# A change to a kernel

A Trainium2 kernel in raw Bass. Each change is traced through the code before it is run; then its result is given, and at the end why.

## The inputs

From the reference program:

~~~python
D_MODEL = 1024
BATCH = 1
SEQ = 512
DEPTH = 1
MIX_WIDTH = D_MODEL
CONV_WIDTH = MIX_WIDTH // 2
CONV_GROUPS = 8
CONV_K = 3
MLSTM_HEADS = 4
MLSTM_V_DIM = (MIX_WIDTH - CONV_WIDTH) // MLSTM_HEADS
MLSTM_QK_DIM = MLSTM_V_DIM // 2
CHUNK = 128
D_FF = 2816
FFN_RESIDUAL_SCALE = 0.5
EPS = 1e-6
NEG_INF = -1e30
IN_SIZES = (CONV_WIDTH, CONV_WIDTH, CONV_WIDTH,
            MLSTM_HEADS * MLSTM_QK_DIM, MLSTM_HEADS * MLSTM_QK_DIM,
            MLSTM_HEADS * MLSTM_V_DIM, MLSTM_HEADS * MLSTM_V_DIM,
            2 * MLSTM_HEADS, 2 * MLSTM_HEADS)
W_IN_COLS = sum(IN_SIZES)
N_HEADS = 16
HEAD_DIM = D_MODEL // N_HEADS
D_ATTN = N_HEADS * HEAD_DIM
BLOCK_Q = 128
SB_SCALE = HEAD_DIM ** -0.5
POOL_WINDOWS = (2, 4, 8, 16)
N_POOL_GROUPS = len(POOL_WINDOWS)
D_POOL = D_MODEL
POOL_GROUP_DIM = D_POOL // N_POOL_GROUPS
SPLITS = (D_ATTN, D_ATTN, D_ATTN, D_ATTN, D_POOL, D_POOL, D_MODEL, D_MODEL)
IN_COLS = sum(SPLITS)
_drawn_inputs = setup_inputs
def setup_inputs(seed=0):
    out = dict(first_inputs(seed))
    for name, value in second_inputs(seed + 1).items():
        if name != "x":
            out[name + "_2"] = value
    return out
def setup_inputs(seed=0):
    import zlib
    import numpy as np
    out = dict(_drawn_inputs(seed))
    spreads = {}
    factors = {'conv_b': 4.475,
     'gate_i_bias': 8.0,
     'mlstm_norm': 3.189,
     'norm_ffn2_post': 3.614,
     'norm_gain_2': 8.0,
     'b_ada_2': 8.0,
     'pool_scale_2': 8.0}
    for name, (base, spread) in spreads.items():
        noise = np.random.default_rng([zlib.crc32(name.encode()), seed]).standard_normal(out[name].shape)
        drawn = base * np.exp(spread * noise) if base else spread * noise
        out[name] = __import__('jax').numpy.asarray(drawn.astype(out[name].dtype))
    for name, factor in factors.items():
        out[name] = (out[name] * factor).astype(out[name].dtype)
    return out
~~~

## The kernel

This version passes the check below. Parts that the changes do not touch are left out, as marked.

~~~python
import concourse.bass as bass
from concourse import mybir
from contextlib import ExitStack
fp32 = mybir.dt.float32
f32r = mybir.dt.float32r
bf16 = mybir.dt.bfloat16
ALU = mybir.AluOpType
ACT = mybir.ActivationFunctionType
AX = mybir.AxisListType
P = 128
T = 512
TB = T // P
D = 1024
KD = D // P
FF = 2816
KF = FF // P
# ... lines 17 to 22 left out
COLS = slice(0, T // 2), slice(T // 2, T)
HEADS = 4
DK = 64
DV = 128
# ... lines 27 to 31 left out
NFO = KF // 2
PLAIN = (2, 2)
SEVEN = tuple(NFO - n for n in PLAIN)
GATED = 4
PLAIN_AT, SEVEN_AT = (0, PLAIN[0]), (0, SEVEN[0], SEVEN[0] + SEVEN[1])
PRODS = 7
# ... lines 38 to 72 left out
        for step in during[k]:
# ... lines 74 to 78 left out
        for step in during[k]:
# ... lines 80 to 82 left out
MIX_OUT = (0, 2, 3, 1)
PRODUCTS = ("B11", "T1", "T2", "B22", "T3", "B21", "T4")
T_SUMS = {"T1": 1, "T2": 2, "T3": 3, "T4": 4}
S_READY = {"T1": 1, "B22": 2, "T3": 3, "T2": 4}
OPENS = ("B11", "T1", "B21")
# ... lines 88 to 93 stand in the diff
          7: [("Q", 1, 1), ("T", 0, 2), ("T", 0, 3), ("Q", 1, 2)], 9: [("Q", 1, 3)],
          10: [("PV", 0), ("T", 1, 0), ("T", 1, 1)], 13: [("T", 1, 2), ("T", 1, 3)]}
ATT_ACT = {0: [("v2",), ("Q", 0, 0), ("sum", 1), ("Q", 0, 1), ("hi", 0, 0), ("V",)], 1: [("Q", 0, 2)], 2: [("Q", 0, 3), ("gah",)],
# ... lines 97 to 107 left out
        self.engine, self.sem, self.base, self.n, self.i, self.per = engine, sem, 0, 0, None, 0
# ... lines 109 to 115 left out
        at = self.base + self.n
# ... lines 117 to 120 left out
def program(nc, a, out):
    with ExitStack() as ctx:
        keep = ctx
        def sb(name, shape, dt=fp32, where=None):
            return (where or keep).enter_context(nc.sbuf_tensor(name, shape, dt))
# ... lines 126 to 133 stand in the diff
        sq = sb("sq", [P, 2, T])
        rstd = sb("rstd", [P, T])
        r4 = sb("r4", [P, TB])
        acc = sb("acc", [P, T])
# ... lines 138 to 146 left out
        par = sb("par", [P, P])
# ... lines 148 to 155 left out
        h7 = sb("h7", [P, T])
        v4 = sb("v4", [P, TB])
        room = sb("room", [P, 24])
        with ExitStack() as phase:
            hid = sb("hid", [P, KF, T], where=phase)
            up1 = sb("up1", [P, 2, T // 2], where=phase)
            gate1 = sb("gate1", [P, 2, T // 2], where=phase)
            gate2 = sb("gate2", [P, 2, T // 2], where=phase)
            with ExitStack() as inner:
                ada_raw = sb("ada_raw", [P, 2, KD // 2, ADA], where=inner)
            with ExitStack() as inner:
# ... lines 167 to 176 stand in the diff
            sb("first_rows", [P, KD - 2, T], where=phase)
            last_up = sb("last_up", [P, T], where=phase)
        with ExitStack() as phase:
# ... lines 180 to 224 left out
        with ExitStack() as phase:
# ... lines 226 to 236 left out
                be = sb("be", [P, 2, T], where=inner)
# ... lines 238 to 247 left out
                p1 = sb("p1", [P, 2, T], where=inner)
            mg = sb("mg", [P, KD, T], where=phase)
            hsh = sb("hsh", [P, 3, KD // 2, T // 2], f32r, where=phase)
# ... lines 251 to 256 stand in the diff
        up_0, gate_0, gate_1 = (tile[:].rearrange("p (c t) -> p c t", c=2) for tile in (rstd, h7, acc))
        up_1 = last_up[:].rearrange("p (c t) -> p c t", c=2)
        ps = ctx.enter_context(nc.psum_tensor("ps", [P, 8, T], fp32))
# ... lines 260 to 274 left out
        gt_done = sem("gt_done")
        t_done, ah_done, a_ready = sem("t_done"), sem("ah_done"), sem("a_ready")
        silu_done, hid_ready = sem("silu_done"), sem("hid_ready")
        raw_block = {name: sem(f"raw_{name}") for name in ("B11", "B12", "B21", "B22")}
# ... lines 279 to 284 stand in the diff
        h6_done = sem("h6_done")
        ev_done, rs_done = sem("ev_done"), sem("rs_done")
        ada_in = [sem(f"ada_in{i}") for i in range(2)]
# ... lines 288 to 376 left out
        def by_pair(ap):
            return ap.rearrange("p (c t) -> p c t", c=2)
# ... lines 379 to 410 left out
        def ring_of(tiles, f, k):
            tile, at = tiles[(BASE_IN[f] + RING[k] // 2) % 2], RING[k] % 2 * SLOT // 2
            return tile[:, at:at + SLOT // 2].rearrange("p (k c) -> p k c", c=CB)
        def t4_of(f):
            return t4g[:] if f == 2 else t4[:]
        def weight_of(f, name):
# ... lines 417 to 422 stand in the diff
                return ah[:, low, COLS[name == "T2"]], al[:, low, COLS[name == "T2"]]
            if name in ("B21", "T4"):
                return ah[:, high, COLS[name == "T4"]], al[:, high, COLS[name == "T4"]]
            n = {"T1": 0, "T3": 1, "B22": 2}[name]
            return (hsh[:, n, :, :], hsl[:, n, :, :]) if f == 2 else (sh[:, n, :, :], sl[:, n, :, :])
# ... lines 428 to 430 left out
        def _(sp):
# ... lines 432 to 442 left out
            def ffn(base_in, w_in, base_out, w_out):
# ... lines 444 to 465 left out
                def pair_blocks(i):
# ... lines 467 to 469 left out
                    sp.wait_ge(p_lo, i * PRODS + (PRODS * n + 2))
# ... lines 471 to 473 left out
                    sp.wait_ge(p_lo, i * PRODS + (PRODS * n + 4))
                    block("B22", bass.ds(gate, CB))
                    sp.wait_ge(p_lo, i * PRODS + (PRODS * n + 6))
# ... lines 477 to 487 left out
                sp.wait_ge(p_lo, PRODS * last + 4)
                load(base_out, w_out[:, 0:2, :])
                sp.wait_ge(p_lo, PRODS * last + 6)
# ... lines 491 to 496 left out
                sp.wait_ge(lo_done, base_out + NFO - 2)
# ... lines 498 to 538 left out
            for c in range(1, GATED):
                n = SEVEN_AT[2] + c - 1
                sp.wait_ge(p_lo, PRODS * n + 2)
# ... lines 542 to 544 left out
                sp.wait_ge(p_lo, PRODS * n + 4)
                gated_block("B22", c)
                sp.wait_ge(p_lo, PRODS * n + 6)
                gated_block("B21", c)
            n = SEVEN_AT[2] + GATED - 1
            sp.wait_ge(p_lo, PRODS * n + 4)
            load(S_OUT, WHO[:, 0:2, :])
            sp.wait_ge(p_lo, PRODS * n + 6)
# ... lines 553 to 567 left out
        def _(pool):
# ... lines 569 to 592 left out
            def add_residual(stage):
                for h in range(2):
                    for q in range(1, 4):
                        c = PAIR[q]
                        pool.wait_ge(t_done, 8 * T_OF[stage] + 4 * h + q + 1)
                        nc.gpsimd.tensor_tensor(xT[:, c:c + 2, COLS[h]], by_pair(tt[:, q % 2, :]), xT[:, c:c + 2, COLS[h]],
# ... lines 599 to 604 stand in the diff
            add_residual(1)
            pool.wait_ge(slot_used, S_MIX + 2)
            nc.gpsimd.memset(ql[:].bitcast(fp32), 0.0)
# ... lines 608 to 613 left out
            for p in range(2):
                for u in range(4):
                    if p:
                        pool.wait_ge(E_done, u + 1)
# ... lines 618 to 623 stand in the diff
            with pool.Fori(1, 4) as i:
                for b in range(2):
                    pool.wait_ge(ada_step, i * 2 + (b - 1))
                    ada_load(pool.snap(i), b)
            for j in range(1, KD - 1, 2):
                k = ORDER[j]
                pool.wait_ge(t_done, 8 * T_OF[5] + j + 1)
                nc.gpsimd.tensor_tensor(xT[:, k, :], t_of(j), xT[:, k, :], ALU.add).then_inc(x_odd, 1)
# ... lines 632 to 639 left out
            for h in range(2):
                for q in range(1, 4 - h):
# ... lines 642 to 644 left out
                    nc.gpsimd.tensor_tensor(facc[:, h, :], fsq[:, 4 * h, :] if q == 1 else facc[:, h, :], fsq[:, 4 * h + q, :],
                                            ALU.add).then_inc(acc_step, 1)
                if h == 0:
                    pool.wait_ge(acc_step, ACC[7] + 3)
                    nc.gpsimd.tensor_tensor(fold[:, COLS[0]], facc[:, 0, COLS[0]], facc[:, 0, COLS[1]], ALU.add).then_inc(acc_step, 1)
        @block.scalar
        def _(act):
# ... lines 652 to 656 left out
            def hi(n, i=0):
# ... lines 658 to 661 left out
                nc.scalar.activation(wh[n % 2][:], raw[n % 2][:], ACT.Copy).then_inc(hi_done, 2 if n + 1 in AHEAD else 1)
# ... lines 663 to 686 left out
            def pre_norm(stage, pre, x_stage, shift=False):
                squares(stage, lambda j, k: act.wait_ge(*((x_ready, XB[x_stage] + j // 2 + 1) if j % 2 == 0 else (x_odd, XO[x_stage] + j // 2 + 1))))
                root(stage)
                for j, k in enumerate(ORDER):
                    act.wait_ge(t_done, 8 * T_OF[stage] + j + 1)
                    if shift:
                        nc.scalar.activation(ah[:, k, :], tt[:, j % 2, :], ACT.Identity, bias=mod[:, k:k + 1]).then_inc(ah_done, 1)
                    else:
                        nc.scalar.activation(ah[:, k, :], tt[:, j % 2, :], ACT.Copy).then_inc(ah_done, 1)
            def turned_hi(h, j):
# ... lines 697 to 700 left out
                nc.scalar.activation(ah[:, k, COLS[h]], x_turned(h, j), ACT.Copy, scale=pcol("norm_ffn1_pre", k)).then_inc(ah_done, 1)
# ... lines 702 to 705 left out
            def carry_over(stage, last, gain, x_stage, pre_gain):
                o, base = HALVED[stage], 8 * HALVED[stage]
                def squared(h, q):
# ... lines 709 to 711 left out
                    if h == 1 and q == 0:
                        nc.scalar.activation(target[:, 0, :], ps[:, 6, COLS[1]], ACT.Square)
                        act.wait_ge(h7_done, o + 1)
                        nc.scalar.activation(target[:, 1, :], h7[:, COLS[0]], ACT.Square).then_inc(sq_done, 1)
# ... lines 716 to 722 left out
                def spread_copy(h):
                    act.wait_ge(t_done, base + 4 * h + 1)
                    nc.scalar.activation(rstd[:, COLS[h]], ps[:, (7, 5)[h], COLS[0]], ACT.Copy).then_inc(rs_done, 1)
                def high(h, q):
                    act.wait_ge(*((x_ready, XB[x_stage] + h + 1) if q == 0 else (x_odd, XO[x_stage] + 3 * h + q)))
                    for k in ORDER[2 * q:2 * q + 2]:
                        nc.scalar.activation(ah[:, k, COLS[h]], xT[:, k, COLS[h]], ACT.Copy, scale=pcol(pre_gain, k)).then_inc(ah_done, 1)
                def next_square(h, q):
                    c = PAIR[q]
                    act.wait_ge(sum_done, NORM[stage] + h + 1)
                    nc.scalar.activation(by_pair(sq2_of(o, h)[:, q, :]), xT[:, c:c + 2, COLS[h]], ACT.Square).then_inc(sq_done, 1)
# ... lines 734 to 767 left out
            def ffn(f, stage, base_in, base_out, first):
                def unit(j, i=0):
                    act.wait_ge(hid_ready, i * 2 + (f * NFO + j + 1))
                    if j >= 2:
                        act.wait_ge(slot_used, i * 2 + (base_out + j - 1))
                    else:
                        act.wait_ge(p_used, PRODS * last + 3)
                    nc.scalar.activation(rh(j), hid[:, bass.ds(i * 4 + 2 * j, 2), :], ACT.Copy).then_inc(rhi_done, 1)
                first_pair = SEVEN_AT[f]
                last = first_pair + SEVEN[f] - 1
                def plain(i):
# ... lines 779 to 791 left out
                    act.wait_ge(gt_done, i + (PLAIN_AT[f] + 1))
                    nc.scalar.activation(sg, gt, ACT.Silu).then_inc(silu_done, 1)
                def high(k, i, n):
                    name = PRODUCTS[k]
# ... lines 796 to 798 left out
                        act.wait_ge(raw_block[name], i * 32 + 16 * (n + 1))
                    nc.scalar.activation(ring_of(wh, f, k), weight_of(f, name), ACT.Copy).then_inc(p_hi, 1)
                def moving_sum(target, source):
# ... lines 802 to 813 stand in the diff
                    half = slice(0, SLOT // 2), slice(SLOT // 2, SLOT)
                    def out_half(k):
                        tile, at = base_out % 2, half[k]
                        act.wait_ge(raw_full[tile], landed[base_out])
                        nc.scalar.activation(wh[tile][:, at], raw[tile][:, at], ACT.Copy).then_inc(hi_done if k else hi_front, 1)
                    if begin:
                        act.wait_ge(slot_used, base_out)
# ... lines 821 to 826 stand in the diff
                    if not begin:
# ... lines 828 to 840 stand in the diff
                        unit(1)
                    gate(0)
# ... lines 843 to 845 left out
                    else:
                        high(0, i, n + 1)
# ... lines 848 to 859 left out
                high(0, 0, first_pair)
                high(1, 0, first_pair)
                pair(0, 0, begin=True)
                pair(0, 1)
                with act.Fori(1, (SEVEN[f] - 1) // 2) as i:
                    pair(i, 0)
                    pair(i, 1)
                if SEVEN[f] % 2 == 0:
# ... lines 868 to 873 stand in the diff
                        hi(base_out + j + 2, i)
                        unit(j + 2, i)
                hi(base_out + 10)
                unit(10)
                first()
# ... lines 879 to 885 left out
            nc.scalar.activation(wh[0][:, FIRST], raw[0][:, FIRST], ACT.Copy).then_inc(hi_first, 1)
# ... lines 887 to 889 left out
            nc.scalar.activation(wh[0][:, OTHER], raw[0][:, OTHER], ACT.Copy).then_inc(hi_done, 1)
# ... lines 891 to 913 left out
            nc.scalar.activation(sc[:], par[:, col["c_2"]:col["c_2"] + KD], ACT.Silu).then_inc(sc_done, 1)
# ... lines 915 to 928 left out
            def mixer_step(kind, *step):
# ... lines 930 to 969 left out
                elif kind == "split":
                    unit = MIX_OUT[step[0]]
                    act.wait_ge(u_mm, 8)
                    act.wait_ge(*(evacuated[0, "bg"] if step[0] == 0 else (y_done, 2)))
                    nc.scalar.activation(yh[:, step[0], :, :], y_unit[unit], ACT.Copy).then_inc(rhi_done, 1)
# ... lines 975 to 995 left out
            nc.scalar.activation(ah[:, 0:2, :], y_unit[3], ACT.Copy).then_inc(rhi_done, 1)
            hi(S_MO + 1)
            act.wait_ge(*evacuated[1, "bg"])
            nc.scalar.activation(ah[:, 2:4, :], y_unit[1], ACT.Copy).then_inc(rhi_done, 1)
# ... lines 1000 to 1010 left out
            def att_step(step, r):
# ... lines 1012 to 1039 left out
                elif kind == "gah":
                    act.wait_ge(ga_done, r)
                    nc.scalar.activation(gah[:, r - 1:r, :] if isinstance(r, int) else gah[:, bass.ds(act.snap(r - 1), 1), :],
                                         ga[:].unsqueeze(1), ACT.Copy).then_inc(gah_done, 1)
# ... lines 1044 to 1270 left out
        def _(dve):
            chain = Chain(dve, dve_self)
            def lo(n, i=0):
                dve.wait_ge(hi_done, i * 2 + (n + 1))
                nc.vector.tensor_tensor(wl[n % 2][:], raw[n % 2][:], wh[n % 2][:].bitcast(fp32), ALU.subtract).then_inc(lo_done, 2 if n + 1 in AHEAD else 1)
            def lo_ahead(n):
                dve.wait_ge(ahead_hi, AHEAD[n])
                high, low = weights(n)
# ... lines 1279 to 1302 left out
            def pre_norm(stage, pre, gain, between, shift=False):
# ... lines 1304 to 1306 left out
                def scaled(j):
                    if j >= 2:
                        dve.wait_ge(a_ready, READY[pre] + j - 1)
                    k = ORDER[j]
                    nc.vector.scalar_tensor_tensor(tt[:, j % 2, :], xT[:, k, :], gain(k), ps[:, 7, :], ALU.mult, ALU.mult).then_inc(t_done, 1)
                scaled(0)
                for j, k in enumerate(ORDER):
# ... lines 1314 to 1316 left out
                    if shift:
                        nc.vector.scalar_tensor_tensor(al[:, k, :], tt[:, j % 2, :], mod[:, k:k + 1], ah[:, k, :].bitcast(fp32),
                                                       ALU.add, ALU.subtract).then_inc(a_ready, 1)
                    else:
                        nc.vector.tensor_tensor(al[:, k, :], tt[:, j % 2, :], ah[:, k, :].bitcast(fp32), ALU.subtract).then_inc(a_ready, 1)
# ... lines 1322 to 1329 left out
            def carry_over(stage, last, gain, x_stage, pre, pre_gain, early):
                o, base = HALVED[stage], 8 * HALVED[stage]
                def squares_added(h, q):
# ... lines 1333 to 1335 left out
                    nc.vector.tensor_tensor(acc[:], sq_of(o, h, 0) if q == 1 else acc[:], sq_of(o, h, q), ALU.add).then_inc(acc_step, 1)
                def normed(h, q):
# ... lines 1338 to 1345 left out
                    if n == 4:
                        nc.vector.tensor_tensor(target[:, 0, :], gained_of(o, 1, 6), spread, ALU.mult)
                        nc.vector.scalar_tensor_tensor(target[:, 1, :], h7[:, COLS[0]], pcol(gain, 7), spread, ALU.mult, ALU.mult).then_inc(t_done, 1)
# ... lines 1349 to 1351 left out
                def added(h):
                    c = PAIR[0]
                    dve.wait_ge(t_done, base + 4 * h + 1)
                    nc.vector.tensor_tensor(xT[:, c:c + 2, COLS[h]], by_pair(tt[:, 0, :]), xT[:, c:c + 2, COLS[h]], ALU.add).then_inc(x_ready, 1)
                def low(h, q):
# ... lines 1357 to 1361 left out
                def next_squares(h, step):
# ... lines 1363 to 1366 left out
                    else:
                        nc.vector.tensor_tensor(tile[:, 0, :], tile[:, 0, :], tile[:, 1, :], ALU.add).then_inc(acc_step, 1)
# ... lines 1369 to 1371 left out
                nc.vector.tensor_copy(h7[:, COLS[0]], ps[:, 7, COLS[1]]).then_inc(h7_done, 1)
# ... lines 1373 to 1403 left out
            def add_squares(stage):
                for j in range(1, 7):
                    dve.wait_ge(sq_done, 8 * stage + j + 1)
                    dve.wait_ge(*((sum_done, NORM[stage]) if j == 1 else (acc_step, ACC[stage] + j - 1)))
                    nc.vector.tensor_tensor(acc[:], sq[:, 0, :] if j == 1 else acc[:], sq[:, j % 2, :], ALU.add).then_inc(acc_step, 1)
            def post_norm(stage, o, last, gain, x_stage):
                add_squares(stage)
                variance(stage, 7)
                def scaled(j):
                    if j >= 4:
                        dve.wait_ge(*((x_ready, XB[x_stage] + j // 2 - 1) if j % 2 == 0 else (x_odd, XO[x_stage] + j // 2 - 1)))
                    k = ORDER[j]
                    dve.wait_ge(*((h6_done, 1) if j == 1 else whole(o, last, j)))
                    nc.vector.scalar_tensor_tensor(t_of(j), (h7[:], h6)[j] if j < 2 else ps[:, k, :], pcol(gain, k), rstd[:] if j else ps[:, 7, :],
                                                   ALU.mult, ALU.mult).then_inc(t_done, 1)
                def added(j):
                    k = ORDER[j]
                    dve.wait_ge(t_done, 8 * T_OF[stage] + j + 1)
                    if j == KD - 1:
                        dve.wait_ge(x_odd, XO[x_stage] + 3)
                    nc.vector.tensor_tensor(xT[:, k, :], t_of(j), xT[:, k, :], ALU.add).then_inc(x_odd if j % 2 else x_ready, 1)
                scaled(0)
                chain.link(nc.vector.tensor_copy(rstd[:], ps[:, 7, :]))
                for j in range(KD):
                    if j + 1 < KD:
                        scaled(j + 1)
                    if j % 2 == 0 or j == KD - 1:
# ... lines 1431 to 1437 stand in the diff
                first_pair = SEVEN_AT[f]
                last = first_pair + SEVEN[f] - 1
                def scaled_gate(i):
                    dve.wait_ge(slot_used, i * 2 + (base_in + 1))
                    bank = 6 if isinstance(i, int) and i == 0 else 0
                    nc.vector.tensor_tensor(gt, ps[:, bank:bank + 2, :], r2, ALU.mult).then_inc(gt_done, 1)
                def plain_hidden(i):
                    dve.wait_ge(silu_done, i + (PLAIN_AT[f] + 1))
                    dve.wait_ge(slot_used, i * 2 + (base_in + 2))
                    nc.vector.tensor_tensor(hid[:, bass.ds(i * 2, 2), :], sg, ps[:, 2:4, :], ALU.mult).then_inc(hid_ready, 1)
# ... lines 1448 to 1459 left out
                def low(k, i, n):
                    dve.wait_ge(p_hi, i * 2 * PRODS + (PRODS * n + k + 1))
                    nc.vector.tensor_tensor(ring_of(wl, f, k), weight_of(f, PRODUCTS[k]), ring_of(wh, f, k).bitcast(fp32), ALU.subtract).then_inc(p_lo, 1)
                def weight_sum(name, i, n, before=True):
                    if name == "T3" or before:
                        dve.wait_ge(p_lo, i * 2 * PRODS + (PRODS * n + {"T1": -2, "T2": -4, "T3": 2, "T4": 0}[name]))
                    for block in {"T1": ("B11", "B12"), "T2": ("B22",), "T3": (), "T4": ("B21",)}[name]:
                        dve.wait_ge(raw_block[block], i * 32 + 16 * (n + 1))
                    if name == "T4" or name == "T2":
                        dve.wait_ge(t_sum, i * 8 + (4 * n + (1 if name == "T2" else 2)))
# ... lines 1470 to 1472 left out
                def moving_low(low, high, source, n):
                    dve.wait_ge(s_hi, 4 * f + n)
                    nc.vector.tensor_tensor(low, source, high.bitcast(fp32), ALU.subtract).then_inc(s_ready, 1)
                def hidden(i, par, h):
                    n = first_pair + par
                    at = hid[:, bass.ds(i * 4 + 2 * (PLAIN[f] + par), 2), COLS[h]]
                    if h == 0:
                        dve.wait_ge(gate_silu, i * 4 + (2 * n + 1))
                        dve.wait_ge(joined, i * 6 + (3 * n + 3))
                        nc.vector.tensor_tensor(at, at, up1[:], ALU.mult).then_inc(half_done, 1)
                    else:
# ... lines 1484 to 1490 stand in the diff
                    part = nc.vector.tensor_tensor(wl[tile][:, at], raw[tile][:, at], wh[tile][:, at].bitcast(fp32), ALU.subtract)
                    if k:
                        part.then_inc(lo_done, 1)
                def pair(i, par, begin=False, end=False):
                    n = first_pair + par
# ... lines 1496 to 1505 stand in the diff
                        low(2, i, n)
                    else:
                        hidden(i, par - 1, 0)
                        low(2, i, n)
                        hidden(i, par - 1, 1)
                    weight_sum("T4", i, n, before=f > 0 or not begin)
                    low(3, i, n)
                    low(4, i, n)
                    low(5, i, n)
                    if not end:
                        weight_sum("T1", i, n + 1)
                    low(6, i, n)
                    if end:
# ... lines 1519 to 1535 stand in the diff
                    join(up1, BANK2)
                    if not end:
                        low(1, i, n + 1)
                        weight_sum("T3", i, n + 1)
                    else:
                        out_half(1)
                        hidden(i, par, 0)
                        hidden(i, par, 1)
# ... lines 1544 to 1546 left out
                nc.vector.tensor_tensor(x22, x21, x22, ALU.add).then_inc(s_sum, 1)
# ... lines 1548 to 1606 left out
            nc.vector.tensor_copy(par[:, 0:KD], ps[:, 7, 0:KD]).then_inc(gain_ready, 1)
            dve.wait_ge(gain_ready, 1)
            def first_lo(half, ready, done):
                dve.wait_ge(ready, 1)
                nc.vector.tensor_tensor(wl[0][:, half], raw[0][:, half], wh[0][:, half].bitcast(fp32), ALU.subtract).then_inc(done, 1)
# ... lines 1612 to 1626 left out
            for j in range(1, 7):
# ... lines 1628 to 1632 left out
                nc.vector.tensor_tensor(acc[:], sq[:, 0, :] if j == 1 else acc[:], sq[:, j % 2, :], ALU.add).then_inc(acc_step, 1)
# ... lines 1634 to 1646 left out
            def first_bank():
                dve.wait_ge(*whole(2, S_ATT - 1, 0))
                nc.vector.tensor_copy(h7[:], ps[:, 7, :]).then_inc(h7_done, 1)
            def modulated():
# ... lines 1651 to 1653 left out
                nc.vector.tensor_tensor(gmod[:], gmod[:], par[:, col["norm_gain_2"]:col["norm_gain_2"] + 8], ALU.mult).then_inc(mod_done, 1)
# ... lines 1655 to 1657 left out
            def mixer_step(kind, *step):
# ... lines 1659 to 1663 left out
                elif kind == "rows" and step[0] == 0:
                    dve.wait_ge(gate_mm, 1)
                    nc.vector.tensor_tensor(zrow, ps[:, 4, :], rstd[:], ALU.mult).then_inc(zr_done, 1)
# ... lines 1667 to 1685 left out
                elif kind == "prep":
# ... lines 1687 to 1691 left out
                    nc.vector.scalar_tensor_tensor(dg, Mb[:, 2 * h + d, :].rearrange("p (b t) -> p b t", t=P), -1.0,
                                                   mask[:].unsqueeze(1).to_broadcast([P, TB, P]), ALU.mult, ALU.add).then_inc(dg_done, 1)
# ... lines 1694 to 1702 left out
                elif kind == "div":
# ... lines 1704 to 1706 left out
                    blocks = ps[:, 6:8, 0:2 * (DV + 1)].rearrange("p w (b d) -> p w b d", d=DV + 1)
# ... lines 1708 to 1752 left out
                elif kind == "split":
                    unit = MIX_OUT[step[0]]
# ... lines 1755 to 1805 left out
            for j in range(2):
                unit = MIX_OUT[2 + j]
# ... lines 1808 to 1975 left out
            low, high = slice(0, KD // 2), slice(KD // 2, KD)
# ... lines 1977 to 2093 left out
            def new_x(h, j):
                k = ORDER[j]
                dve.wait_ge(*half_whole(3, S_END - 1, h, j))
                nc.vector.scalar_tensor_tensor(xT[:, k, COLS[h]], ps[:, k, COLS[h]], mod[:, 16 + k:17 + k], xT[:, k, COLS[h]],
                                               ALU.mult, ALU.add).then_inc(x_ready, 1)
# ... lines 2099 to 2117 left out
        def _(pe):
# ... lines 2119 to 2207 left out
            def half_slot(n, h, j, banks):
                k = ORDER[j]
                high, low = weights(n)
# ... lines 2211 to 2231 left out
            def spread(stage, bank):
                pe.wait_ge(rstd_done, NORM[stage] + 1)
                for b in range(TB):
                    last = nc.tensor.transpose(ps[:, bank, b * P:(b + 1) * P], r4[:, b:b + 1].to_broadcast([P, P]), ident[:])
                last.then_inc(rb_done, 1)
            def modulation_sums(part):
                for j in range(4 * part, 4 * part + 4):
# ... lines 2239 to 2244 stand in the diff
                    bank = {"T1": BANK5, "B22": BANK5, "B21": BANK2}.get(name, BANK1[par])
                    if name in S_READY:
                        pe.wait_ge(s_ready, 4 * f + (4 if f == 2 else S_READY[name]))
                    if name in ("T2", "B22", "T3"):
                        pe.wait_ge(copied, i * 6 + (3 * n + ("T2", "B22", "T3").index(name) + 1))
                    elif name == "T4":
                        pe.wait_ge(joined, i * 6 + (3 * n + 2))
# ... lines 2252 to 2257 stand in the diff
                            for part in range(2):
                                nc.tensor.matmul(ps[:, bank, COLS[nb]], ring_of(wh, f, k)[:, kk, nb * P:(nb + 1) * P], (high, low)[part][:, kk, :],
                                                 start=name in OPENS and nb == 0 and kk == 0 and part == 0, stop=False, skip_group_check=True)
                    pe.wait_ge(p_lo, i * 2 * PRODS + (PRODS * n + k + 1))
                    for nb in range(2):
                        for kk in range(KD // 2):
                            last = nc.tensor.matmul(ps[:, bank, COLS[nb]], ring_of(wl, f, k)[:, kk, nb * P:(nb + 1) * P], high[:, kk, :],
                                                    start=False, stop=kk == KD // 2 - 1, skip_group_check=True)
                    last.then_inc(p_used, 1)
            def ffn(f, pre, stage, base_in, base_out, o):
                def first_pairs():
# ... lines 2269 to 2294 left out
                    pe.wait_ge(hid_ready, 1)
                    in_slot(base_in + 3, 0, 2, (ah, al))
                def pair_halves():
# ... lines 2298 to 2300 left out
                    for j in range(KD):
# ... lines 2302 to 2306 left out
                        if j % 2:
                            if j == 1:
                                pe.wait_ge(ev_done, 8 * 1 + 7)
                                pe.wait_ge(hid_ready, PLAIN[0])
# ... lines 2311 to 2329 left out
                    pe.wait_ge(hid_ready, NFO + 1)
# ... lines 2331 to 2340 left out
                if SEVEN[f] % 2:
                    products(f, SEVEN[f] // 2, 0)
                def unit(j, i=0, **more):
                    out_slot(base_out + j, i, (rh(j), rl(j)), i * 2 + ((R_F1, R_F2)[f] + j + 1), **more)
                def free(c):
                    if c == 2:
                        pe.wait_ge(hid_ready, f * NFO + PLAIN[f])
                    elif c == BANK5:
# ... lines 2349 to 2357 stand in the diff
                unit(9)
                if f:
# ... lines 2360 to 2474 left out
            def free(c):
# ... lines 2476 to 2482 left out
            for j in range(3):
                moving = (yh[:, j, :, :], yl[:, j, :, :]) if j < 2 else (ah[:, 0:2, :], al[:, 0:2, :])
# ... lines 2485 to 2596 left out
            def free(c):
# ... lines 2598 to 2607 left out
            for j in range(3):
                out_slot(S_OUT + j, 0, (oh[:, 2 * j:2 * j + 2, :], ol[:, 2 * j:2 * j + 2, :]), R_OUT + j + 1, first=j == 0,
                         blocks=[6, 7, 2, 3, BANK1[0], BANK5, BANK2, BANK1[1]], before=free if j == 0 else None)
# ... lines 2611 to 2684 left out
~~~

## The check

Each version is built for the chip and then run in the instruction-level simulator with its race detector on. The run must end, and the outputs must be finite and agree with the reference within bounds. A version can fail by a data race, a semaphore race, a deadlock, NaN or inf, wrong values, a read of memory that it has not written, or a refusal by the build. The simulator fills memory that was never written with NaN and refuses most reads of bytes that still belong to an earlier tile. The race detector takes semaphore waits and drains, with what follows from them, as order. Queue order serves between TensorE's matmuls and transposes, except in the row-tile case below; on another engine it does not order a compute instruction's write after an earlier compute instruction's read, whatever the distance. It also counts as data races, when nothing orders them, two engines on one PSUM bank and 32-partition quadrant, reads included; two matmuls from different row tiles of one tiling mode into one bank and quadrant; and two Pool instructions in which different Q7 cores both read or both write the same 16 partitions, the cores being counted from each operand's start partition. A wait on an engine's compute instruction covers its earlier compute instructions. Most reads of SBUF or PSUM bytes last written under another tensor's name are refused, padding included.

## Change 1, to the kernel above

~~~diff
--- before.py
+++ after.py
@@ -88,6 +88,7 @@
 RING = (0, 1, 2, 3, 0, 1, 2)
 ADA = 3 * D // 4
 BANK1, BANK2, BANK5 = (0, 1), 4, 5
+SIDE = 6
 BRANCH_BANK = (4, 2, 0, 2, 0, 2, 0, 2)
 MIX_READ = {entry[:2]: n + 1 for n, entry in enumerate(MIXER)}
 ATT_PE = {0: [("Q", 0, 0), ("Q", 0, 1), ("PV", 1), ("V",)], 1: [("Q", 0, 2)], 2: [("Q", 0, 3)], 4: [("T", 0, 0), ("T", 0, 1), ("Q", 1, 0)],
@@ -126,8 +127,8 @@
         def sem(name):
             return ctx.enter_context(nc.semaphore(name))
         xT = sb("xT", [P, KD, T])
-        ah = sb("ah", [P, KD, T], f32r)
-        al = sb("al", [P, KD, T], f32r)
+        both = sb("both", [P, 2, KD, T], f32r)
+        ah, al = both[:, 0], both[:, 1]
         raw = [sb(f"raw{i}", [P, SLOT]) for i in range(2)]
         wh = [sb(f"wh{i}", [P, SLOT], f32r) for i in range(2)]
         wl = [sb(f"wl{i}", [P, SLOT], f32r) for i in range(2)]
@@ -167,10 +168,11 @@
                 sb("beside", [P, 1024], where=inner)
                 xh = sb("xh", [P, SLOT], f32r, where=inner)
                 xl = sb("xl", [P, SLOT], f32r, where=inner)
-            sh = sb("sh", [P, 3, KD // 2, T // 2], f32r, where=phase)
-            sl = sb("sl", [P, 3, KD // 2, T // 2], f32r, where=phase)
+            both_sums = sb("both_sums", [P, 2, 3, KD // 2, T // 2], f32r, where=phase)
+            sh, sl = both_sums[:, 0], both_sums[:, 1]
             t4 = sb("t4", [P, KD // 2, CB], where=phase)
             ada = sb("ada", [P, 3 * D], where=phase)
+            whole2 = sb("whole2", [P, 2, T // 2], where=phase)
         with ExitStack() as phase:
             xtok = sb("xtok", [P, TB, D], where=phase)
         with ExitStack() as phase:
@@ -251,6 +253,7 @@
             t4g = sb("t4g", [P, KD // 2, CB], where=phase)
             sb("zb_stays", [P, KD, T], where=phase)
             hsl = sb("hsl", [P, 3, KD // 2, T // 2], f32r, where=phase)
+        up1_side, gate1_side = (tile[:].rearrange("p (c t) -> p c t", c=2) for tile in (acc, h7))
         sb2, p2, sz = tt, sq, h7
         pvl, v2 = acc, rstd
         oh, ol = gah, gal
@@ -279,6 +282,7 @@
         t_sum, p_hi, p_lo, p_used = sem("t_sum"), sem("p_hi"), sem("p_lo"), sem("p_used")
         xg_done, s_sum, s_hi, s_ready = sem("xg_done"), sem("s_sum"), sem("s_hi"), sem("s_ready")
         copied, joined, gate_ready, gate_silu, half_done = sem("copied"), sem("joined"), sem("gate_ready"), sem("gate_silu"), sem("half_done")
+        side_copied, side_added, high_joined, last_joined = sem("side_copied"), sem("side_added"), sem("high_joined"), sem("last_joined")
         rhi_done, rlo_done = sem("rhi_done"), sem("rlo_done")
         ahead_hi = sem("ahead_hi")
         h7_done = sem("h7_done")
@@ -417,6 +421,15 @@
             if name in T_SUMS:
                 return {"T1": t1, "T2": t2, "T3": t1, "T4": t4_of(f)}[name]
             return raw_of(f, name)
+        def high_side(par):
+            return ps[:, SIDE * par:SIDE * par + 2, 0:T // 2]
+        def low_side(par):
+            return ps[:, SIDE * par:SIDE * par + 2, T // 2:T]
+        def both_of(f, name):
+            if name == "T3":
+                return both_sums[:, :, 1, :, :]
+            low, high = slice(0, KD // 2), slice(KD // 2, KD)
+            return both[:, :, high if name == "T4" else low, COLS[name != "B11"]]
         def moving_of(f, name):
             low, high = slice(0, KD // 2), slice(KD // 2, KD)
             if name in ("B11", "T2"):
@@ -599,6 +612,30 @@
                                                 ALU.add).then_inc(x_odd, 1)
             def ada_load(i, b):
                 pool.dma_start(ada_raw[:, b, :, :], WAD[:, 4 * b:4 * b + 4, bass.ds(i * ADA, ADA)]).then_inc(ada_in[b], 16)
+            def sides(f):
+                r_half = [rstd[:, COLS[h]].unsqueeze(1).to_broadcast([P, 2, T // 2]) for h in range(2)]
+                first = SEVEN_AT[f]
+                def added(i, n, step, tile, side):
+                    pool.wait_ge(copied, i * 6 + (3 * n + step))
+                    nc.gpsimd.tensor_tensor(tile[:], tile[:], side, ALU.add).then_inc(side_added, 1)
+                def scaled(i, n, h, tile):
+                    pool.wait_ge(joined, i * 6 + (3 * n + h + 1))
+                    nc.gpsimd.tensor_tensor(tile[:], tile[:], r_half[h], ALU.mult).then_inc(gate_ready, 1)
+                def pair(i, par):
+                    n = first + par
+                    added(i, n, 1, up1, up1_side)
+                    added(i, n, 3, gate1, gate1_side)
+                    scaled(i, n, 0, gate1)
+                    scaled(i, n, 1, gate2)
+                pool.wait_ge(gt_done, PLAIN_AT[f] + PLAIN[f])
+                pair(0, 0)
+                pair(0, 1)
+                with pool.Fori(1, SEVEN[f] // 2) as i:
+                    pair(i, 0)
+                    pair(i, 1)
+                if SEVEN[f] % 2:
+                    pair(SEVEN[f] // 2, 0)
+            sides(0)
             pool.wait_ge(rlo_done, 2)
             nc.gpsimd.memset(gh[:].bitcast(fp32), 0.0)
             nc.gpsimd.memset(gl[:].bitcast(fp32), 0.0).then_inc(gpad, 1)
@@ -618,6 +655,7 @@
                     row = 32 * (u % 2) + 2 * p + u // 2
                     pool.dma_start(Mb[:, u, :], spare[row:row + 1, :].partition_broadcast(P)).then_inc(row_in[u], 16)
             add_residual(3)
+            sides(1)
             pool.wait_ge(p_used, PRODS * (SEVEN[0] + SEVEN[1]))
             for b in range(2):
                 ada_load(0, b)
@@ -802,12 +840,18 @@
                     act.wait_ge(s_sum, 4 * f + {"S1": 1, "S3": 2, "S2": 3, "S4": 4}[source])
                     at = {"S1": (1, 1), "S3": (1, 0), "S2": (0, 0), "S4": (0, 1)}[source]
                     nc.scalar.activation(target, xg_quarter(f, *at), ACT.Copy).then_inc(s_hi, 1)
+                def last_side(i, par):
+                    act.wait_ge(hid_ready, i * 2 + (f * NFO + PLAIN[f] + par))
+                    nc.scalar.activation(whole2[:], low_side(par % 2), ACT.Copy).then_inc(side_copied, 1)
                 def pair(i, par, begin=False, end=False):
                     n = first_pair + par
                     def used(k):
                         act.wait_ge(p_used, i * 2 * PRODS + (PRODS * n + k))
                     def product(target, bank):
-                        nc.scalar.activation(target[:], ps[:, bank, :].rearrange("p (c t) -> p c t", c=2), ACT.Copy).then_inc(copied, 1)
+                        nc.scalar.activation(target[:], by_pair(ps[:, bank, :]), ACT.Copy).then_inc(copied, 1)
+                    def sided_product(target, side):
+                        nc.scalar.activation(target[:], high_side(par % 2), ACT.Copy)
+                        nc.scalar.activation(side, low_side(par % 2), ACT.Copy).then_inc(copied, 1)
                     def gate(h):
                         act.wait_ge(gate_ready, i * 4 + (2 * n + h + 1))
                         nc.scalar.activation(hid[:, bass.ds(i * 4 + 2 * (PLAIN[f] + par), 2), COLS[h]], (gate1, gate2)[h][:], ACT.Silu).then_inc(gate_silu, 1)
@@ -821,6 +865,7 @@
                         moving_sum(ah[:, 0:KD // 2, COLS[1]], "S2")
                     else:
                         used(0)
+                        last_side(i, par - 1)
                     high(2, i, n)
                     high(3, i, n)
                     used(1)
@@ -828,13 +873,13 @@
                         act.wait_ge(half_done, i * 2 + n)
                     elif f:
                         act.wait_ge(half_done, n)
-                    product(up1, BANK1[par % 2])
+                    sided_product(up1, up1_side)
                     high(4, i, n)
                     used(2)
                     product(gate2, BANK5)
                     high(5, i, n)
                     used(3)
-                    product(gate1, BANK1[par % 2])
+                    sided_product(gate1, gate1_side)
                     high(6, i, n)
                     if end:
                         unit(0)
@@ -868,6 +913,7 @@
                     pair(SEVEN[f] // 2 - 1, 0)
                 pair((SEVEN[f] - 1) // 2, (SEVEN[f] - 1) % 2, end=True)
                 act.wait_ge(p_used, PRODS * (last + 1))
+                last_side((SEVEN[f] - 1) // 2, (SEVEN[f] - 1) % 2)
                 hi(base_out + 1)
                 with act.Fori(0, 4) as i:
                     for j in range(2):
@@ -1431,7 +1477,6 @@
                         added(j)
             def ffn(f, stage, base_in, base_out, first):
                 r2 = rstd[:].unsqueeze(1).to_broadcast([P, 2, T])
-                r_half = [rstd[:, COLS[h]].unsqueeze(1).to_broadcast([P, 2, T // 2]) for h in range(2)]
                 def unit(j, i=0):
                     dve.wait_ge(rhi_done, i * 2 + ((R_F1, R_F2)[f] + j + 1))
                     nc.vector.tensor_tensor(rl(j), hid[:, bass.ds(i * 4 + 2 * j, 2), :], rh(j).bitcast(fp32), ALU.subtract).then_inc(rlo_done, 1)
@@ -1484,7 +1529,10 @@
                         dve.wait_ge(gate_silu, i * 4 + (2 * n + 2))
                         dve.wait_ge(p_used, i * 2 * PRODS + PRODS * (n + 1))
                         dve.wait_ge(half_done, i * 2 + (n + 1))
-                        nc.vector.tensor_tensor(at, ps[:, BANK1[par % 2], :].rearrange("p (c t) -> p c t", c=2), at, ALU.mult).then_inc(hid_ready, 1)
+                        dve.wait_ge(side_copied, i * 2 + (n + 1))
+                        nc.vector.tensor_tensor(whole2[:], high_side(par % 2), whole2[:], ALU.add).then_inc(last_joined, 1)
+                        dve.wait_ge(last_joined, i * 2 + (n + 1))
+                        nc.vector.tensor_tensor(at, whole2[:], at, ALU.mult).then_inc(hid_ready, 1)
                 def out_half(k):
                     tile, at = base_out % 2, slice(k * SLOT // 2, (k + 1) * SLOT // 2)
                     dve.wait_ge(*((hi_done, base_out + 1) if k else (hi_front, f + 1)))
@@ -1496,10 +1544,11 @@
                     def used(k):
                         dve.wait_ge(p_used, i * 2 * PRODS + (PRODS * n + k))
                     def join(tile, bank):
-                        nc.vector.tensor_tensor(tile[:], ps[:, bank, :].rearrange("p (c t) -> p c t", c=2), tile[:], ALU.add).then_inc(joined, 1)
-                    def scaled(tile, h):
-                        dve.wait_ge(joined, i * 6 + (3 * n + h + 1))
-                        nc.vector.tensor_tensor(tile[:], tile[:], r_half[h], ALU.mult).then_inc(gate_ready, 1)
+                        nc.vector.tensor_tensor(tile[:], by_pair(ps[:, bank, :]), tile[:], ALU.add).then_inc(joined, 1)
+                    def sided_join(tile):
+                        nc.vector.tensor_tensor(tile[:], high_side(par % 2), tile[:], ALU.add).then_inc(high_joined, 1)
+                        dve.wait_ge(high_joined, i * 2 + (n + 1))
+                        nc.vector.tensor_tensor(tile[:], low_side(par % 2), tile[:], ALU.add).then_inc(joined, 1)
                     if begin:
                         plain_hidden(PLAIN[f] - 1)
                         moving_low(al[:, 0:KD // 2, COLS[1]], ah[:, 0:KD // 2, COLS[1]], xg_quarter(f, 0, 0), 4)
@@ -1519,17 +1568,16 @@
                         unit(0)
                     used(4)
                     dve.wait_ge(copied, i * 6 + (3 * n + 3))
+                    dve.wait_ge(side_added, i * 4 + (2 * n + 2))
                     join(gate1, BANK5)
                     if not end:
                         weight_sum("T2", i, n + 1)
-                    scaled(gate1, 0)
                     if end:
                         unit(1)
                     used(5)
-                    join(gate2, BANK1[par % 2])
+                    sided_join(gate2)
                     if not end:
                         low(0, i, n + 1)
-                    scaled(gate2, 1)
                     if end:
                         out_half(0)
                     used(6)
@@ -2239,6 +2287,18 @@
                     last = nc.tensor.matmul(ps[:, 6, j:j + P], ada[:, j * P:(j + 1) * P], ones[:], start=True, stop=True)
                 if part == 5:
                     last.then_inc(ada_mm, 1)
+            def sided(f, i, n, k, par):
+                moving = both_of(f, PRODUCTS[k])
+                for nb in range(2):
+                    for kk in range(KD // 2):
+                        nc.tensor.matmul(ps[:, SIDE * par + nb, :].rearrange("p (s t) -> p s t", s=2), ring_of(wh, f, k)[:, kk, nb * P:(nb + 1) * P],
+                                         moving[:, :, kk, :], start=k == 0 and kk == 0, stop=False, skip_group_check=True)
+                pe.wait_ge(p_lo, i * 2 * PRODS + (PRODS * n + k + 1))
+                for nb in range(2):
+                    for kk in range(KD // 2):
+                        last = nc.tensor.matmul(ps[:, SIDE * par + nb, 0:T // 2], ring_of(wl, f, k)[:, kk, nb * P:(nb + 1) * P], moving[:, 0, kk, :],
+                                                start=False, stop=kk == KD // 2 - 1, skip_group_check=True)
+                last.then_inc(p_used, 1)
             def products(f, i, par, begin=False):
                 n = SEVEN_AT[f] + par
                 for k, name in enumerate(PRODUCTS):
@@ -2252,6 +2312,9 @@
                     elif name == "B11" and begin:
                         pe.wait_ge(*((branch_read, 7) if f == 2 else (gt_done, PLAIN_AT[f] + PLAIN[f])))
                     pe.wait_ge(p_hi, i * 2 * PRODS + (PRODS * n + k + 1))
+                    if f < 2 and name in ("B11", "T2", "T3", "T4"):
+                        sided(f, i, n, k, par)
+                        continue
                     high, low = moving_of(f, name)
                     for nb in range(2):
                         for kk in range(KD // 2):
@@ -2349,9 +2412,12 @@
                         pe.wait_ge(joined, 3 * (SEVEN_AT[f] + SEVEN[f]) - 2)
                     elif c == BANK2:
                         pe.wait_ge(joined, 3 * (SEVEN_AT[f] + SEVEN[f]))
-                    elif c == BANK1[1 - SEVEN[f] % 2]:
+                    elif c == earlier:
+                        pe.wait_ge(hid_ready, (f + 1) * NFO - 1)
+                    elif c == later:
                         pe.wait_ge(hid_ready, (f + 1) * NFO)
-                unit(0, first=True, blocks=[6, 7, 2, 3, BANK1[SEVEN[f] % 2], BANK5, BANK2, BANK1[1 - SEVEN[f] % 2]], before=free)
+                earlier, later = SIDE * (SEVEN[f] % 2), SIDE * (1 - SEVEN[f] % 2)
+                unit(0, first=True, blocks=[2, 3, earlier, earlier + 1, BANK5, BANK2, later, later + 1], before=free)
                 with pe.Fori(0, 4) as i:
                     unit(1, i)
                     unit(2, i)
~~~

### Trace

1. Hunks in order.
 - `SIDE = 6`: the side accumulators are banks 0,1 (par 0) and 6,7 (par 1).
 - `both` and `both_sums` hold `ah/al` and `sh/sl` side by side. `whole2` is new, [P,2,256].
 - `up1_side` and `gate1_side` view `acc` and `h7`. There are four new semaphores.
 - `high_side`, `low_side` and `both_of` are new helpers.
 - Pool gains `sides(0)` before the `gh` memset and `sides(1)` after `add_residual(3)`.
 - ScalarE gains `last_side` and `sided_product`.
 - VectorE: `hidden` goes through `whole2`. `scaled` moves to Pool, and `sided_join` and a `side_added` wait are added.
 - PE gains `sided` for B11, T2, T3, T4 when f < 2. `free` and `blocks` change.

2. Operands of `sided`. Does `both_of` match `moving_of`? B11: low rows, COLS[0]. T2: low, COLS[1]. T4: high, COLS[1]. T3: sum index 1. All agree. `moving[:, :, kk, :]` is 2 x 256 = 512 columns and the output is one 2 KiB bank, which is the largest legal matmul output. Columns 0:256 receive wh*ah and 256:512 receive wh*al; the low pass adds wl*ah to 0:256. High side plus low side equals the old three-part sum.

3. Accumulation flags. `start=k == 0 and kk == 0` fires once per nb, each in its own bank. The Trainium skill's PSUM page says a first matmul clears bits over the whole bank, so the old `nb == 0` guard is not needed: nb 0 and nb 1 no longer share a bank. T2, T3 and T4 find the bits set on all 512 columns and add. Columns 256:512 never get `stop`, but that page says the last flag has no effect, and `skip_group_check` is set.

4. Trip counts. NFO = 11, PLAIN = 2, SEVEN = 9. Pool runs pairs (0,0), (0,1), i = 1..3 twice, then (4,0): 9. `side_added` grows by 18 per ffn. For f = 1, n starts at 9, and VectorE's first wait is 2*9+2 = 20, which is right. At i = 3, par 1, f = 0: 12 + 2 + 2 = 16, the eighth pair's second add. Last: 16 + 0 + 2 = 18.

5. `up1` and `acc`. ScalarE writes both after p_used 7N+1 and increments `copied` to 3N+1. Pool waits for that and adds. VectorE waits `side_added` 2N+2 before joining `gate1`, which also covers the `up1` add, so `join(up1, BANK2)` is ordered. Can pair N+1's ScalarE copy overwrite `acc` while Pool reads it? ScalarE waits `half_done` N+1, incremented by VectorE after that `side_added` wait. Closed, and `h7` follows the same chain.

6. `gate1` and `gate2`. Pool scales after joined 3N+1 and 3N+2. ScalarE waits `gate_ready` 2N+1 and 2N+2. `sided_join` does two in-place adds on `gate2` with `high_joined` waited for between them, so the VectorE read-after-write is fenced. `rstd` is read by Pool after gt_done 2, a VectorE instruction that itself reads `rstd`. Later VectorE work follows `gate_silu`, hence Pool's reads.

7. Does dropping `scaled` from VectorE free a write too early? ScalarE's next `gate2` copy follows p_used of T1 in pair N+1. That T1 needs the p_hi and p_lo of pair N+1, whose ScalarE instructions follow on the same queue; a wait covers earlier ones. The exact place of `gate(1)` is in left-out lines.

8. `whole2`. The first `last_side` is in pair(0,1): it waits hid_ready f*11+2, then copies banks 0,1. Pair(1,0): par -1, `par % 2` = 1, banks 6,7, wait hid_ready 3 (pair 0 consumed). Last: (4,0) waits 8+2 = 10. VectorE waits `side_copied` 1, 2, ..., 9 correspondingly, reads high side, increments `last_joined`, waits for it, then multiplies. Each overwrite comes after `hid_ready` of the previous reader.

9. Bank sharing. Do ScalarE and VectorE ever read one side bank together? In `hidden` VectorE reads only after `side_copied`. In `sided_join` ScalarE's reads are behind copied 3N+3, already waited for. PE's T2 waits copied 3N+1, T3 copied 3N+3, T4 joined 3N+2. T4 is complete before `last_side` because `used(0)` is p_used 7N for the next pair.

10. Reuse of a pair of banks at n+2. B11 has no wait of its own beyond `begin`. The preceding T4(n+1) waits joined 3(n+1)+2, and VectorE issues that after `hidden(n, 1)`, itself after `side_copied`. Closed. Banks 6,7 first serve pair 1; plain gate 0 read them at gt_done 1, and PE waited for gt_done 2.

11. Output start. SEVEN odd gives earlier = 6, later = 0, so blocks are [2,3,6,7,5,4,0,1], all eight. Bank 6 waits hid_ready 10 (2 plain + 8 pairs), bank 0 waits 11. The last pair has par 0, banks 0,1, which matches. For f = 1 these are 21 and 22.

12. Deadlock. At pair n+1 ScalarE waits for hidden(n-1), whose `side_copied` was given in pair n. VectorE's `low(2)` for n+1 comes before hidden(n,1) and needs only `high(2)` after `last_side`. At the end ScalarE waits p_used 63, runs `last_side`, and VectorE's last hidden proceeds; its `out_half(1)` needs an earlier ScalarE instruction. Pool's order, copied 3n+1, copied 3n+3, joined 3n+1, joined 3n+2, is the producers' order. No cycle appears.

13. Pool placement. After `sides(0)` Pool waits rlo_done 2, which is also reached near the last pair, so `gh` is not starved. Could `gh` or `gl` overlie `whole2`, which is still read after rlo_done 2? Their allocation lines are left out. The total space cannot be formed either; growth is 2 KiB per partition. Pool touches only SBUF in the new code, each core on its own partitions.

14. Nothing printed breaks. The riskiest new access is `whole2` together with the two-engine reads of banks 0,1,6,7, closed by `side_copied` and `hid_ready`. What remains is the unseen placement of `whole2` relative to tiles written early, and the space. The forecast is a pass.

Verdict before the run: it passes the check (chance of passing: 75 in 100).

### Result

The version passed the check. It also gave the right result on a Trainium2 chip.

## Why change 1 passed

A near version was refused by the build:

~~~text
AssertionError: tensor_tensor: in0 and in1 cannot both be in PSUM; an instruction reads at most one non-scalar input from PSUM (copy one to SBUF first)
  line 1698, in _: ffn(0, 0, S_F1I, S_F1O, gates_lo)
  line 1607, in ffn: pair(0, 1)
  line 1553, in pair: hidden(i, par - 1, 1)
  line 1527, in hidden: nc.vector.tensor_tensor(whole2[:], high_side(par % 2), low_side(par % 2), ALU.add).then_inc(last_joined, 1)
~~~

From that version to this one (the hunks that bear on the fault; 3 others are left out):

~~~diff
--- before.py
+++ after.py
@@ -283,5 +283,5 @@
         xg_done, s_sum, s_hi, s_ready = sem("xg_done"), sem("s_sum"), sem("s_hi"), sem("s_ready")
         copied, joined, gate_ready, gate_silu, half_done = sem("copied"), sem("joined"), sem("gate_ready"), sem("gate_silu"), sem("half_done")
-        side_added, high_joined, last_joined = sem("side_added"), sem("high_joined"), sem("last_joined")
+        side_copied, side_added, high_joined, last_joined = sem("side_copied"), sem("side_added"), sem("high_joined"), sem("last_joined")
         rhi_done, rlo_done = sem("rhi_done"), sem("rlo_done")
         ahead_hi = sem("ahead_hi")
@@ -841,4 +841,7 @@
                     at = {"S1": (1, 1), "S3": (1, 0), "S2": (0, 0), "S4": (0, 1)}[source]
                     nc.scalar.activation(target, xg_quarter(f, *at), ACT.Copy).then_inc(s_hi, 1)
+                def last_side(i, par):
+                    act.wait_ge(hid_ready, i * 2 + (f * NFO + PLAIN[f] + par))
+                    nc.scalar.activation(whole2[:], low_side(par % 2), ACT.Copy).then_inc(side_copied, 1)
                 def pair(i, par, begin=False, end=False):
                     n = first_pair + par
@@ -863,4 +866,5 @@
                     else:
                         used(0)
+                        last_side(i, par - 1)
                     high(2, i, n)
                     high(3, i, n)
@@ -910,4 +914,5 @@
                 pair((SEVEN[f] - 1) // 2, (SEVEN[f] - 1) % 2, end=True)
                 act.wait_ge(p_used, PRODS * (last + 1))
+                last_side((SEVEN[f] - 1) // 2, (SEVEN[f] - 1) % 2)
                 hi(base_out + 1)
                 with act.Fori(0, 4) as i:
@@ -1525,5 +1530,6 @@
                         dve.wait_ge(p_used, i * 2 * PRODS + PRODS * (n + 1))
                         dve.wait_ge(half_done, i * 2 + (n + 1))
-                        nc.vector.tensor_tensor(whole2[:], high_side(par % 2), low_side(par % 2), ALU.add).then_inc(last_joined, 1)
+                        dve.wait_ge(side_copied, i * 2 + (n + 1))
+                        nc.vector.tensor_tensor(whole2[:], high_side(par % 2), whole2[:], ALU.add).then_inc(last_joined, 1)
                         dve.wait_ge(last_joined, i * 2 + (n + 1))
                         nc.vector.tensor_tensor(at, whole2[:], at, ALU.mult).then_inc(hid_ready, 1)
~~~

The easiest break is the final join of the second up half, because both partial sums lie in PSUM. The near version gave VectorE `high_side(par % 2), low_side(par % 2)` in one `tensor_tensor`. The build refused it: at most one non-scalar input may come from PSUM. The Trainium skill's PSUM page gives the same limit and says that trn2 reads the second such input as zeros without an error.

Here `nc.scalar.activation(whole2[:], low_side(par % 2), ACT.Copy)` first moves the low side to SBUF, and VectorE then adds `high_side(par % 2), whole2[:]`. `sided_join` also reads one PSUM side per instruction.

The new copy is ordered on both sides. `dve.wait_ge(side_copied, i * 2 + (n + 1))` holds VectorE until the copy is done, which also keeps the two engines' reads of that bank pair apart. `act.wait_ge(hid_ready, ...)` keeps the next copy from overwriting `whole2` before its last reader. In the add, `last_joined` separates the write of `whole2` from the multiply that reads it.

Three other hunks between the two versions are not printed. The build of the near version stopped at the operand check, so the rest of that version was never tested.

The trace in hindsight. The forecast was right. Steps 8 and 9 decided it: the `side_copied`, `last_joined` and `hid_ready` chain, with counts 1 to 9 and hid_ready 2, 3 and 10 for f = 0, recounts correctly. The one-PSUM-input rule, which explains why the ScalarE copy exists, was never stated or tested against `hidden` and `sided_join`.

Step 10 is false in "B11 has no wait of its own beyond `begin`": `pe.wait_ge(p_hi, i * 2 * PRODS + (PRODS * n + k + 1))` also stands before its matmuls. Its chain through T4 still holds.

Steps 7 and 13 rested on left-out lines: the place of `gate(1)`, the allocation of `gh` and `gl`, and the space total. So did step 12, for ScalarE's `out_half(1)`. The pass settles these doubts for this version.

To carry over. When a change splits an accumulator into two PSUM parts that VectorE must add, check that each such instruction takes at most one tensor input from PSUM. Then check that the SBUF copy of the other part is waited for before it is read, and is not overwritten before its last reader.
